# A change to a kernel

A Trainium2 kernel in Tile. Each change is traced through the code before it is run; then its result is given, and at the end why.

## The inputs

From the reference program:

~~~python
D_MODEL = 1024
BATCH = 1
SEQ = 256
DEPTH = 2
CHUNK = 64
Q_BLOCK = 128
NORM_EPS = 1e-6
RWKV_HEADS = 8
RWKV_HEAD_DIM = 64
RWKV_WIDTH = RWKV_HEADS * RWKV_HEAD_DIM
DECAY_LORA = 64
ICLR_LORA = 64
GATE_LORA = 128
DECAY_SCALE = math.exp(-0.5)
LNX_EPS = 64e-5
MLA_HEADS = 8
Q_LORA = 384
KV_LORA = 256
QK_NOPE = 64
QK_ROPE = 32
V_HEAD = 64
ROPE_THETA = 10000.0
D_FF = 2816
N_EXPERTS = 8
TOP_K = 2
D_FF_EXPERT = 3584
N_DENSE = (DEPTH + 1) // 2
N_MOE = DEPTH // 2
SHIFT_SIZES = (RWKV_WIDTH, RWKV_WIDTH, RWKV_WIDTH, DECAY_LORA, ICLR_LORA, GATE_LORA)
REST_SIZES = (Q_LORA, KV_LORA, QK_ROPE, D_MODEL, D_MODEL)
SHIFT_WIDTH = sum(SHIFT_SIZES)
IN_WIDTH = SHIFT_WIDTH + sum(REST_SIZES)
kernel_name = 'hybrid_rwkv7_mla_moe_adaln_block'
~~~

The reference program's inputs, by name, type and shape:

~~~text
x: float32 [1, 256, 1024]
c: float32 [1, 1024]
positions: int32 [1, 256]
ada_w: float32 [2, 2, 1024, 3072]
ada_b: float32 [2, 2, 3072]
norm_mix: float32 [2, 1024]
norm_ffn: float32 [2, 1024]
norm_final: float32 [1024]
w_in: float32 [2, 1024, 4512]
tshift_mu: float32 [2, 1792]
w0: float32 [2, 512]
w_up: float32 [2, 64, 512]
a0: float32 [2, 512]
a_up: float32 [2, 64, 512]
g_up: float32 [2, 128, 512]
k_k: float32 [2, 512]
k_a: float32 [2, 512]
r_k: float32 [2, 8, 64]
lnx_g: float32 [2, 512]
lnx_b: float32 [2, 512]
rwkv_out: float32 [2, 512, 1024]
q_norm: float32 [2, 384]
w_qb: float32 [2, 384, 768]
kv_norm: float32 [2, 256]
w_kvb: float32 [2, 256, 1024]
mla_out: float32 [2, 512, 1024]
w_o: float32 [2, 1024, 1024]
ffn_w1: float32 [1, 1024, 2816]
ffn_w3: float32 [1, 1024, 2816]
ffn_w2: float32 [1, 2816, 1024]
router_w: float32 [1, 1024, 8]
router_b: float32 [1, 8]
moe_w1: float32 [1, 8, 1024, 3584]
moe_w3: float32 [1, 8, 1024, 3584]
moe_w2: float32 [1, 8, 3584, 1024]
~~~

## The kernel

This version passes the check below. Parts that the changes do not touch are left out, as marked.

~~~python
import math
from contextlib import ExitStack
import numpy as np
import concourse.bass as bass
import concourse.tile as tile
from concourse import mybir
from concourse._compat import with_exitstack
import concourse._compat as _compat
def _warn_once_fixed(msg, *args, **kwargs):
    kwargs.pop("level", None)
_compat.warn_once_per_call_stack = _warn_once_fixed
_compat.log.warn_once_per_call_stack = _warn_once_fixed
# ... lines 13 to 21 left out
OP = mybir.AluOpType
AX = mybir.AxisListType
PSUM = bass.MemoryType.PSUM
DRAM = bass.MemoryType.DRAM
D = 1024
T = 256
KB = D // 128
RW = 512
NE = 8
# ... lines 31 to 36 left out
SMALL = (1, 3, 5)
PLACE = (0, 5, 1, 6, 2, 7, 3, 4)
GROUPS = ((0,), (1, 2), (3, 4), (5, 6), (7,))
NONE = 1024.0
def _consts():
    p = np.arange(128)
    both, parts, late = {}, {}, {}
# ... lines 44 to 98 left out
def _pack_params(inp):
    cols = np.empty((128, NPRM), np.float32)
    def put(key, v):
        o, w = PRM_OFF[key]
        cols[:, o:o + w] = np.asarray(v).reshape(w, 128).T
    for l in range(2):
        for n, _ in _PRM:
# ... lines 106 to 109 left out
    return cols
class Stream:
    def __init__(self, k, pool, name, raw, bufs, piece, pbufs, ahead, ppool=None, more=(), keep=0):
# ... lines 113 to 119 stand in the diff
        r = len(self.tiles)
        self.tiles.append([ap, n, None])
        for o in range(0, n, piece):
            self.units.append([key, r, o, min(piece, n - o), rep, whole, None])
        return -(-n // piece)
    def load(self, upto):
        while self.loaded < min(upto, len(self.tiles)):
            t = self.tiles[self.loaded]
            k, m = self.loaded - self.bufs, len(self.more)
            if k >= m:
                k = (k - m) % (self.bufs + self.keep) - self.bufs + m - self.keep
            if k >= m - self.keep or 0 <= k == self.loaded - self.bufs:
                raw = self.more[k]()
            else:
                raw = self.pool.tile([128, self.raw], F32, name=self.name + "r", tag=self.name + "r", bufs=self.bufs)
            dst = raw[:, :t[1]]
            if not callable(t[0]) and len(t[0].shape) == 3:
                dst = dst.rearrange("p (a b) -> p a b", a=t[0].shape[1])
            self.k.nc.sync.dma_start(dst, t[0]() if callable(t[0]) else t[0])
            t[2] = raw
            self.loaded += 1
    def used(self, u):
        if u + 1 == len(self.units) or self.units[u + 1][1] > self.units[u][1]:
            r, b, m = self.units[u][1], self.bufs, len(self.more)
            self.load(r + 1 + b + m if r < b else max(2 * b + m, r + 1 + b + self.keep))
    def splits(self, upto):
        nc = self.k.nc
        while self.split < min(upto, len(self.units)):
            u = self.units[self.split]
            _, r, o, n, rep, whole, _ = u
            self.load(r + 1)
            if not whole:
                src = self.tiles[r][2][:, o:o + n]
                hi = self.ppool.tile([128, self.piece], F32R, name=self.name + "h", tag=self.name + "h", bufs=self.pbufs)
                lo = self.ppool.tile([128, self.piece], F32R, name=self.name + "l", tag=self.name + "l", bufs=self.pbufs)
                if rep:
                    n *= 4
# ... lines 157 to 166 stand in the diff
                self.used(self.split)
            self.split += 1
    def take(self, key, a=1):
        self.load(self.bufs + len(self.more))
        u = self.units[self.pos]
        upto, left = self.pos + 1, self.ahead
        while left and upto < len(self.units) and self.units[upto][1] < u[1] + self.bufs - 1:
            left -= not self.units[upto][5]
            upto += 1
        self.splits(upto)
        assert u[0] == key, (u[0], key)
        v = "p (a b) -> p a b"
        if u[5]:
            out = self.tiles[u[1]][2][:, :u[3]].rearrange(v, a=a)
        else:
            out = tuple(x.rearrange(v, a=a) for x in u[6])
        self.pos += 1
# ... lines 184 to 189 stand in the diff
        self.tiles, self.loaded, self.pos = [], [], 0
    def add(self, key, ap):
        self.tiles.append((key, ap))
    def load(self, upto):
        while len(self.loaded) < min(upto, len(self.tiles)):
            t = self.pool.tile([128, 1024], F32, name="aw", bufs=self.bufs)
            self.k.tc.keep_in_program_order(self.k.nc.sync.dma_start(t, self.tiles[len(self.loaded)][1]))
            self.loaded.append(t)
    def take(self, key):
        self.load(self.pos + 1)
        assert self.tiles[self.pos][0] == key
        self.pos += 1
        return self.loaded[self.pos - 1]
    def taken(self):
        self.load(self.pos + self.bufs)
PACE = [[0.45, 0.75, 0.3, 0.6, 0.75], [1.0, 1.0, 1.0, 1.4, 0.9]]
AFTER = [(0, 1, 4), (0, 1, 5)] + [(1, 0, ch) for ch in range(6)]
PIN = lambda l, s, ch: (l, s, ch) in AFTER
RAW = 10
# ... lines 209 to 215 stand in the diff
        self.ctx, self.tc, self.nc, self.I, self.out = ctx, tc, tc.nc, I, out
        self.dbg = dbg or {}
    def c(self, name):
        i, o, w = CST_OFF[name]
        return getattr(self, ("cst", "cst1", "cst2")[i])[:, o:o + w]
    def p(self, *key):
        o, w = PRM_OFF[key if len(key) > 1 else key[0]]
        return self.prm[:, o:o + w]
# ... lines 224 to 233 stand in the diff
        mm(out, whi, xhi, start=start, stop=False, skip_group_check=True)
        mm(out, whi, xlo, start=False, stop=False, skip_group_check=True)
        mm(out, wlo, xhi, start=False, stop=stop, skip_group_check=True)
    def rsqrt(self, src, n, eps, scale=1.0):
        v, sp = self.nc.vector, self.small
# ... lines 239 to 242 left out
        v.tensor_scalar(m, src, scale, eps, op0=OP.mult, op1=OP.add)
        v.tensor_scalar(i, m.bitcast(I32), 1, None, op0=OP.logical_shift_right)
        v.tensor_scalar(y, i, -1.0, float(0x5F3759DF), op0=OP.mult, op1=OP.add)
        yf = y.bitcast(F32)
        for _ in range(3):
# ... lines 248 to 255 left out
    def ada(self, l, s, ch):
        v = self.nc.vector
        if (l, s) not in self.mods:
            self.mods[l, s] = (self.keep if l and s else self.wp).tile([128, 24], F32, name=f"mod{l}{s}", bufs=1)
        mod = self.mods[l, s]
        for n in range(4 * ch, 4 * ch + 4):
# ... lines 262 to 268 left out
            if one or n % 4 == 3:
                sl = slice(n if one else 4 * ch, n + 1)
                v.tensor_add(mod[:, sl], mod[:, sl], self.p("ada_b", l, s)[:, sl])
            yield 0.0
    def late(self, n=None):
        now, self.later = self.later[:n], self.later[n:] if n is not None else []
        for f in now:
            f()
    def square(self, kb, sq=None, direct=2):
# ... lines 278 to 283 left out
        if kb == 0 and added:
            sq = self.sq = self.work.tile([128, T], F32, name="sqs", tag="sqs", bufs=1)
        elif sq is None:
            sq = self.work.tile([128, T], F32, name="sq", tag="sq", bufs=3)
        act.activation(sq, self.xT[:, kb, :], AF.Square)
        if kb < added:
# ... lines 290 to 293 left out
            sq = self.sq
# ... lines 295 to 299 left out
    def first_squares(self):
        nc = self.nc
        sq, n = self.hx.tile([128, KB, T], F32R, name="hlo", tag="hlo").bitcast(F32), KB // 2
# ... lines 303 to 308 left out
        for tt in range(2):
# ... lines 310 to 319 left out
        for tt in range(2):
# ... lines 321 to 323 left out
    def modulated(self, mod, gname, l, rb, kbs, h):
# ... lines 325 to 328 left out
        sl = slice(kbs[0], kbs[-1] + 1)
        nc.vector.scalar_tensor_tensor(gs[:, sl], mod[:, 8:16][:, sl], 1.0, self.p(gname, l)[:, sl], op0=OP.add, op1=OP.mult)
        for kb in kbs:
            u = self.work.tile([128, T], F32, name="hu", tag="sq", bufs=3)
            hi, lo = h[0][kb], h[1][kb]
# ... lines 334 to 341 left out
    def unscaled(self, kb, mod, gname, l):
# ... lines 343 to 347 left out
        hi, lo = (x[:, kb, :T] for x in self.xu)
# ... lines 349 to 354 left out
    def aside(self, gen):
        k = 0
        for _ in gen:
            self.late(k)
            k = len(self.later)
            yield
    def plan(self, key, ap, nkb, ncol, piece=512):
        n = nkb * ncol
        return [(key, ap[:, o:o + min(1024, n - o)], min(1024, n - o), dict(piece=piece)) for o in range(0, n, 1024)]
    def proj(self, key, his, los, evac, nkb=KB, ncol=256, per=2, ps=None):
# ... lines 365 to 367 left out
        ps = ps.rearrange("p (a t) -> p a t", a=2)
        for k0 in range(0, nkb, per):
            whi, wlo = self.ws.take(key, per)
            for k in range(per):
                kb = k0 + k
                for b in range(nb):
                    sl = slice(b * 128, b * 128 + 128)
# ... lines 375 to 379 left out
    def setup(self):
        nc, ctx, tc, I = self.nc, self.ctx, self.tc, self.I
        self.keep = ctx.enter_context(tc.tile_pool(name="keep", bufs=1))
        self.small = ctx.enter_context(tc.tile_pool(name="small", bufs=2))
        self.work = ctx.enter_context(tc.tile_pool(name="work", bufs=2))
# ... lines 385 to 390 left out
        self.pos = self.keep.tile([128, 2], I32, name="pos")
# ... lines 392 to 395 left out
    def rotary(self):
        nc, v = self.nc, self.nc.vector
        def room(tag, dt=F32):
            return self.small.tile([128, 32], dt, name="ro" + tag, tag="rs_" + tag)
# ... lines 400 to 403 left out
        for tt in range(2):
# ... lines 405 to 423 left out
    def mix_plan(self, l):
        I, w = self.I, self.I["w_in"][l]
        tiles = {}
# ... lines 427 to 466 left out
        lo, hi = ADA_SPAN[l]
# ... lines 468 to 488 left out
    def mix(self, l, order):
        nc, tc = self.nc, self.tc
        with ExitStack() as st:
# ... lines 492 to 501 left out
            now, need = 0.0, None
            while dense or chains:
                ready = [c for c in chains if c[1] is None or c[1] in self.done]
                first = min(ready, key=lambda c: c[0], default=None)
# ... lines 506 to 528 left out
    def dense(self, l, st, order):
        nc, tc, I = self.nc, self.tc, self.I
# ... lines 531 to 545 left out
            def f(ps):
                if c == 0:
                    self.pk, self.ksq = self.e4("pk"), self.e4("ksq")
                for b in range(2):
                    j = 2 * c + b
                    shifted(self.pk[:, j, :], ps[:, b, :], 4 + j)
                    act.activation(self.ksq[:, j, :], self.pk[:, j, :], AF.Square, scale=self.p("k_k", l)[:, j:j + 1])
                if c:
                    self.done.add("k")
            return f
        def ev_r(c):
            def f(ps):
                if c == 0:
                    self.pr = self.e4("pr")
                for b in range(2):
                    shifted(self.pr[:, 2 * c + b, :], ps[:, b, :], 2 * c + b)
                if c:
                    self.done.add("r")
            return f
        def ev_v(c):
            def f(ps):
                if c == 0:
                    self.pv = self.rp.tile([128, 4, T], F32, name="pv")
                for b in range(2):
                    shifted(self.pv[:, 2 * c + b, :], ps[:, b, :], 8 + 2 * c + b)
                if c:
                    self.done.add("v")
# ... lines 573 to 575 left out
            def f(ps):
                if c == 0:
                    hg = self.hg = self.small.tile([128, 8], F32, name="hg", tag="hg")
                    v.tensor_scalar(hg, mod[:, 16:24], 0.5, None, op0=OP.mult)
                for b in range(2):
                    kb = 2 * c + b
                    v.scalar_tensor_tensor(self.xT[:, kb, :], ps[:, b, :], self.hg[:, kb:kb + 1], self.xT[:, kb, :],
                                           op0=OP.mult, op1=OP.add)
                    self.square(kb)
                    if l == 0:
                        self.unscaled(kb, self.mods[0, 1], "norm_ffn", 0)
                if l == 1:
                    self.route(c)
# ... lines 589 to 591 left out
            def f(ps):
                t = gates[x, c] = gp[0].tile([128, 2, T], F32, name="g" + x, tag="g" + x, bufs=4)
                act.activation(t, ps, AF.Tanh, scale=0.5)
            return f
        def gated(x, c):
            def f(ps):
                g = gates[x, c]
                v.scalar_tensor_tensor(g, g, 1.0, ps, op0=OP.add, op1=OP.mult)
                if c not in merged:
                    merged[c] = g
                    return
                v.tensor_add(g, g, merged[c])
                if not mhl[0]:
                    self.halves(mhl)
                for b in range(2):
                    self.split(mhl[0][2 * c + b], mhl[1][2 * c + b], g[:, b, :])
# ... lines 608 to 658 left out
        for n, units in order:
# ... lines 660 to 679 left out
            elif n == "!gates":
# ... lines 681 to 683 left out
                gp.append(gst.enter_context(tc.tile_pool(name=f"gp{l}", bufs=1, side="right", reuse_waits="tile")))
# ... lines 685 to 715 left out
        nc, I = self.nc, self.I
# ... lines 717 to 746 left out
        for tt in range(2):
# ... lines 748 to 778 left out
        pk, sq = self.pk, self.ksq
        ps = self.pr_("hn")
        sv = ps[:, :16].rearrange("p (a h) -> p a h", a=2)
        b8 = self.c("bones8").rearrange("p (j h) -> p j h", j=4)
        for tt in range(2):
# ... lines 784 to 793 left out
        kk = e4("kk")
# ... lines 795 to 811 left out
        v.scalar_tensor_tensor(ta, ta, 1.0, kk, op0=OP.add, op1=OP.mult)
        yield 1.2
        for q, sl in ((0, 1), (64, 0)):
# ... lines 815 to 819 left out
        for q, sl in ((0, 0), (64, 1)):
# ... lines 821 to 825 left out
        rk = e4("rk")
# ... lines 827 to 829 left out
        self.rk = rk
# ... lines 831 to 854 left out
        m0, m1 = (self.c("half")[:, i:i + 1] for i in range(2))
        blocks = [(p, d, 64 * (1 - p) + 32 * d) for p in range(2) for d in range(2)]
# ... lines 857 to 877 left out
        for dst, src in ((DT, Wt), (Dd, We)):
            v.transpose(dst.rearrange("p (c a t) -> p t a c", c=16, a=2), src.rearrange("p (t a c) -> p t a c", t=16, a=2))
        yield 1.2
        ps = self.pr_("Y0")
# ... lines 882 to 889 left out
        p2 = self.pr_("M0T")
# ... lines 891 to 896 left out
        ps = self.pr_("M0")
# ... lines 898 to 904 left out
        ps = self.pr_("Y1")
# ... lines 906 to 913 left out
        ps = self.pr_("T21")
# ... lines 915 to 931 left out
        for tt in range(2):
# ... lines 933 to 1072 left out
        def f(ps):
            g = self.p(gname, l)
            for b in range(b0, b0 + nb):
                x = ps[:, b - b0, :]
                sq = self.work.tile([128, T], F32, name="msq", tag="sq", bufs=3)
                act.activation(sq, x, AF.Square)
                act.activation(dst[:, 0, b, :], x, AF.Copy, scale=g[:, b:b + 1])
                v.scalar_tensor_tensor(dst[:, 1, b, :], x, g[:, b:b + 1], dst[:, 0, b, :].bitcast(F32),
                                       op0=OP.mult, op1=OP.subtract)
                def end(b=b, sq=sq):
                    for tt in range(2):
                        pe.matmul(self.ssv[:, w, tt, :], sq[:, tt * 128:tt * 128 + 128], self.c(cn),
                                  start=n == "ka" and b == 0 and tt == 0, stop=b == last, skip_group_check=True)
                self.later.append(end)
        return self.proj((l, n), his, los, f, **(dict(ncol=128, per=4) if n == "qa1" else {}))
    def keys(self, l, ch):
# ... lines 1089 to 1093 left out
        ps = [self.pj_("kv") for _ in range(2)]
        for kb in range(2):
            whi, wlo = self.ws.take((l, f"kv{ch}"))
            for tt in range(2):
                sl = slice(tt * 128, tt * 128 + 128)
# ... lines 1099 to 1108 left out
    def queries(self, l, ch):
        if ch == 0:
            self.q = self.mp.tile([128, 2, 768], F32, name="q")
        ps = self.pj_("pj").rearrange("p (a t) -> p a t", a=2)
        for kb in range(3):
            whi, wlo = self.ws.take((l, f"q{ch}"))
            for tt in range(2):
                sl = slice(tt * 128, tt * 128 + 128)
# ... lines 1117 to 1123 left out
    def attend(self, l):
        nc, I = self.nc, self.I
# ... lines 1126 to 1129 left out
        ps = self.pa_("krT")
        for tt in range(2):
# ... lines 1132 to 1156 left out
        es, eTs, qk = {}, {}, {}
# ... lines 1158 to 1176 left out
        def scores(hp, tt):
# ... lines 1178 to 1187 left out
            for a in range(2):
                act.activation(e[:, a, :nk], ps[:, a, :nk], AF.Exp, bias=mx[:, a:a + 1], scale=QK_SCALE,
                               accum_out=rs[:, a:a + 1])
# ... lines 1191 to 1193 left out
        def turned(hp, tt):
            nt = tt + 1
            pt = self.pa_("pT")
            for a in range(2):
                for kt in range(nt):
                    i = a * nt + kt
                    pe.transpose(pt[:, i * 128:i * 128 + 128], es[hp, tt][:, a, kt * 128:kt * 128 + 128], ident)
            eT = eTs[hp, tt] = mp.tile([128, 4, 128], F32, name="eT", tag="eT", bufs=2)
            act.activation(eT[:, :2 * nt, :].rearrange("p i q -> p (i q)"), pt[:, :256 * nt], AF.Copy)
        def weighed(hp, tt):
# ... lines 1204 to 1210 left out
            sl = slice(tt * 128, tt * 128 + 128)
# ... lines 1212 to 1230 left out
        I = self.I
# ... lines 1232 to 1244 left out
    def ffn_step(self, i):
        lo, hi = FFN_SPAN
        n = 4 * len(AFTER)
        return lo <= i < hi and (i - lo + 1) * n // (hi - lo) > (i - lo) * n // (hi - lo)
    def ffn(self):
# ... lines 1250 to 1253 left out
        with ExitStack() as st:
            psa = st.enter_context(tc.tile_pool(name="psacc", bufs=1, space=PSUM))
            psh = st.enter_context(tc.tile_pool(name="psh", bufs=2, space=PSUM))
            fp = st.enter_context(tc.tile_pool(name="fp", bufs=2))
# ... lines 1258 to 1263 left out
            behind = []
            ada = self.aside(x for a in AFTER for x in self.ada(*a))
            for fb in range(nfb + 1):
                if fb < nfb:
# ... lines 1268 to 1273 left out
                    for k0 in (0, 4):
                        for i in range(2):
                            whi, wlo = self.ws.take(("up", fb), 4)
# ... lines 1277 to 1283 left out
                todo = behind[:2 if last else len(behind) - 1]
                n = fb - len(behind)
                del behind[:len(todo)]
                for b0 in (0, 4):
                    ws = [self.ws.take(("down", n), 4) for i in range(len(todo))]
# ... lines 1289 to 1293 left out
                if fb < nfb:
                    sl = fp.tile([128, T], F32, name="silu")
# ... lines 1296 to 1328 left out
        ps = self.pg("sb")[:, :8]
        for kb in range(KB):
# ... lines 1331 to 1333 left out
    def route(self, c):
        act, pe = self.nc.scalar, self.nc.tensor
        x = self.xg.tile([128, 2, T], F32, name="xg", tag="xg", bufs=1)
        for b in range(2):
            kb = 2 * c + b
            act.activation(x[:, b, :], self.xT[:, kb, :], AF.Copy, scale=self.gs[:, kb:kb + 1])
        def logits():
            for b in range(2):
                kb = 2 * c + b
                pe.matmul(self.lT, self.rw[:, kb, :], x[:, b, :], start=kb == 0, stop=kb == KB - 1)
        def turn():
# ... lines 1345 to 1348 left out
            self.split(*(y[:, :, c * 256:c * 256 + 256].rearrange("p t (b d) -> p t b d", b=2) for y in self.ht), pt)
        self.later += [logits, turn]
    def route_end(self):
        self.lgT = self.work.tile([128, T], F32, name="lgT", tag="sq", bufs=3)[0:8]
        self.nc.scalar.activation(self.lgT, self.lT, AF.Copy)
    def moe(self, l):
        nc, tc, I = self.nc, self.tc, self.I
# ... lines 1356 to 1358 left out
        ef, ex, eq, es, mk = (st.enter_context(tc.tile_pool(name=n, bufs=1, reuse_waits="tile"))
                              for n in ("ef", "ex", "eq", "es", "mk"))
        self.ex, self.es, self.eq = ex, es, eq
# ... lines 1362 to 1368 stand in the diff
            pe.transpose(lv[:, tt, :], self.lgT[:, tt * 128:tt * 128 + 128], self.c("ident")[0:8, 0:8])
        rs = self.scale()
        def t28(name):
            return mk.tile([128, 2, 8], F32, name=name)
        def t21(name):
            return mk.tile([128, 2, 1], F32, name=name)
        lg, w, rank, ind = t28("lg"), t28("lw"), t28("rank"), t28("ind")
        for tt in range(2):
            v.scalar_tensor_tensor(lg[:, tt, :], lv[:, tt, :], rs[:, tt:tt + 1], self.sb, op0=OP.mult, op1=OP.add)
        self.dump("lg", lg)
        rsh = mk.tile([128, 2, 2], F32R, name="rsh")
        cmp, eq = (self.work.tile([128, T], F32, name=n, tag="sq", bufs=3)[:, :128]
                   .rearrange("p (a b c) -> p a b c", a=2, b=8) for n in ("cmp", "eq"))
        mine, other = (x.to_broadcast([128, 2, 8, 8]) for x in (lg.unsqueeze(3), lg.unsqueeze(2)))
        v.tensor_tensor(eq, other, mine, op=OP.is_equal)
        v.tensor_tensor(cmp, other, mine, op=OP.is_gt)
        v.tensor_mul(eq, eq, self.c("first").rearrange("p (a b) -> p a b", a=8).unsqueeze(1).to_broadcast([128, 2, 8, 8]))
        v.tensor_add(cmp, cmp, eq)
        v.tensor_reduce(rank, cmp, axis=AX.X, op=OP.add)
        v.tensor_scalar(ind, rank, 2.0, None, op0=OP.is_lt)
        self.split(rsh[:, 0, :], rsh[:, 1, :], rs)
        ps = self.pg("pos")
        pe.matmul(ps[:, 0:8], self.c("before"), ind[:, 0, :], start=True, stop=True)
        pe.matmul(ps[:, 8:16], self.c("ones"), ind[:, 0, :], start=True, stop=False)
        pe.matmul(ps[:, 8:16], self.c("before"), ind[:, 1, :], start=False, stop=True)
        pos = t28("place")
# ... lines 1395 to 1456 stand in the diff
            self.psy = s2.enter_context(tc.tile_pool(name="psy", bufs=1, space=PSUM))
            self.experts(ws, SMALL)
# ... lines 1459 to 1465 stand in the diff
    def room(self, i):
        if i == 2:
            return self.ef("hg")
        n = ("hhi", "hlo")[i]
        return self.hx.tile([128, KB, T], F32R, name=n, tag=n).rearrange("p k t -> p (k t)")
    def tokens(self, group, small, first=False):
# ... lines 1472 to 1475 left out
        wsl = self.ex.tile([128, 2], F32, name="wsl", tag="wsl", bufs=2)
        rooms = [self.room(e % 3) for e in group]
        n0, n1 = 64 * (group[0] in small), 128 * len(group)
# ... lines 1479 to 1481 left out
        for i, (e, x) in enumerate(zip(group, rooms)):
            if e in small:
                x = x[:, :1024].rearrange("p (k s) -> p k s", k=KB)
                hs = x[:, :, 0:64], x[:, :, 64:128]
            else:
                x = x.rearrange("p (i k s) -> p i k s", i=2, k=KB)
                hs = x[:, 0], x[:, 1]
            out[e] = x, *hs, selT[:, i, :], wsl[:, i:i + 1]
        def find(i):
            e = group[i]
            slots, x = self.c("slots"), sel[:, :, i, :]
            if e in small:
                slots, x = slots[:, :64].unsqueeze(1).to_broadcast([128, 2, 64]), x.rearrange("p t (a s) -> p t a s", a=2)
            for tt in range(2):
                v.tensor_scalar(x[:, tt], slots, self.place[:, tt, e:e + 1], None, op0=OP.is_equal)
        pk = [None]
        rsb = self.work.tile([128, T], F32, name="rsb", tag="sq", bufs=3)
        def norms():
            ps = self.pg("rsb")[:, :w]
            for n in range(4):
                pe.matmul(ps, self.rsh[:, n // 2, n % 2:n % 2 + 1].to_broadcast([128, 128]), flat[n % 2], start=n == 0, stop=n == 3)
            act.activation(rsb[:, :w], ps, AF.Copy)
        def gather(kb):
            if kb % 2 == 0:
                pk[0] = self.psy.tile([128, 512], F32, name="py0", tag=f"py{kb // 4}") if kb // 2 % 2 and first else self.pg("hg")
            ps, shift = pk[0][:, kb % 2 * T:kb % 2 * T + w], self.shift2[:, kb:kb + 1]
            for n in range(4):
                pe.matmul(ps, self.ht[n // 2][:, n % 2, kb * 128:kb * 128 + 128], flat[n % 2],
                          start=kb % 2 == 0 and n == 0, stop=n == 3, skip_group_check=True)
            v.tensor_mul(ps, ps, rsb[:, :w])
            o = 0
            for e in group:
                hi, lo = out[e][1][:, kb, :], out[e][2][:, kb, :]
                x = ps[:, o:o + 128 - 64 * (e in small)]
                o += 128 - 64 * (e in small)
                act.activation(hi, x, AF.Identity, bias=shift, scale=1.0)
                v.scalar_tensor_tensor(lo, x, shift, hi.bitcast(F32), op0=OP.add, op1=OP.subtract)
        def back(i):
            e = group[i]
            ps = self.pg("selT")
            for tt in range(2):
                pe.transpose(ps[:, tt * 128:tt * 128 + 128], sel[:, tt, i, :].bitcast(F32), self.c("ident"))
            act.activation(selT[:, i, :], ps[:, :T], AF.Copy)
# ... lines 1525 to 1561 stand in the diff
            _, self.regs = self.nc.values_load_multi_w_load_instructions(
                self.numbers[0:1, 1:8], engines=[mybir.EngineType.SP], min_val=0, max_val=NE - 1,
                skip_runtime_bounds_check_because="each is the number of the one expert with this rank among eight")
        return self.regs[e - 1]
    def experts(self, ws, small):
# ... lines 1567 to 1598 stand in the diff
            return a
        def turned(now, spare=False):
            e, f, a = now
            pt = self.pg("aT")
            if e in small:
                for i in range(2):
                    for k in range(4):
                        o = i * 256 + k * 64
                        pe.matmul(pt[:, o:o + 64], a[i][:, k * 128:k * 128 + 128], self.c("sum2"), start=True, stop=True)
                z = self.work.tile([128, T], F32, name="ez", tag="sq", bufs=3)
                tc.keep_in_program_order(act.activation(z, pt[:, :T], AF.Silu))
# ... lines 1610 to 1616 stand in the diff
                pe.transpose(pt[:, k * 128:k * 128 + 128], a[:, k * 128:k * 128 + 128], self.c("ident"))
            if spare:
                t = self.room(0)
                ahi, alo = t[:, :512], t[:, 512:1024]
            else:
                ahi = self.ex.tile([128, 512], F32R, name="eahi", tag="eahi", bufs=1)
                alo = self.ex.tile([128, 512], F32R, name="ealo", tag="ealo", bufs=1)
            self.split(ahi, alo, pt)
            return ahi, alo
        def down(e, f, aT, py, then=None):
# ... lines 1627 to 1641 stand in the diff
                    y = self.ef().rearrange("p (i c n) -> p i c n", i=2, c=2)
                if last and p == 1:
                    self.split(y[:, 0, 0, :], y[:, 1, 0, :], py[0])
                if last and p == 2:
                    back(e, 0, y, selT)
                    back(e, 2, y, selT)
            if last:
                self.split(y[:, 0, 1, :], y[:, 1, 1, :], py[1])
                back(e, 4, y, selT)
                back(e, 6, y, selT)
                self.late()
                for kb in range(KB):
                    self.turn_out(kb)
            elif ends:
                def weighed(c):
                    if e in small:
                        act.activation(y[:, 0, c, :], py[c], AF.Copy, scale=wsl)
                        v.scalar_tensor_tensor(y[:, 1, c, :], py[c], wsl, y[:, 0, c, :].bitcast(F32),
                                               op0=OP.mult, op1=OP.subtract)
                    else:
                        self.split(y[:, 0, c, :], y[:, 1, c, :], py[c])
                for c in range(2):
                    self.todo.append(lambda c=c: weighed(c))
                for kk in range(0, KB, 2):
                    self.todo.append(lambda kk=kk: back(e, kk, y, selT))
        def back(e, kk, y, selT):
            ps = self.pg("sct").rearrange("p (a t) -> p a t", a=2)
            for a in range(2):
                n = (kk + a) % 4 * 128
                for j in range(2):
                    pe.matmul(ps[:, a, :], y[:, j, kk // 4, n:n + 128], selT, start=a == 0 and j == 0, stop=j == 1,
                              skip_group_check=True)
            if e == NE - 1:
                self.late()
            for a in range(2):
                kb = kk + a
                v.scalar_tensor_tensor(self.xT[:, kb, :], ps[:, a, :], self.gate2[:, kb:kb + 1], self.xT[:, kb, :],
                                       op0=OP.mult, op1=OP.add)
                if e == NE - 1:
                    if kb == 0:
                        self.sums = self.pshh.tile([128, 512], F32, name="ph", tag="pmoe_w1")
                    self.square(kb, direct=4)
        behind, hg = None, self.tokens(GROUPS[0], small, True)
# ... lines 1685 to 1691 stand in the diff
                now = [e, f, a]
# ... lines 1693 to 1699 stand in the diff
        pe, act = self.nc.tensor, self.nc.scalar
        if kb == 0:
            self.fin = [self.pshh.tile([128, 512], F32, name="fo", tag="pmoe_w3") for _ in range(2)]
        if kb == 4:
            self.fin += [self.psy.tile([128, 512], F32, name="fo", tag="py0"), self.pshh.tile([128, 512], F32, name="fo", tag="pmoe_w1")]
        o = self.es.tile([128, 2048], F32, name="er", tag="er", bufs=RAW)[:, :T]
        act.activation(o, self.xT[:, kb, :], AF.Copy, scale=self.p("norm_final")[:, kb:kb + 1])
# ... lines 1707 to 1710 left out
        self.later.append(turn)
    def final(self):
        rs = self.scale()
        for q in range(2):
            for tt in range(2):
                o = self.es.tile([128, 2048], F32, name="er", tag="er", bufs=RAW)[:, :512]
                if tt:
                    self.nc.vector.tensor_scalar(o, self.fin[2 * q + tt], rs[:, tt:tt + 1], None, op0=OP.mult)
                else:
                    self.nc.scalar.activation(o, self.fin[2 * q + tt], AF.Copy, scale=rs[:, tt:tt + 1])
                (self.nc.sync, self.nc.scalar)[tt].dma_start(self.out[tt * 128:tt * 128 + 128, q * 512:q * 512 + 512], o)
    def run(self, stop=None):
        tc = self.tc
        self.setup()
        self.hx = self.ctx.enter_context(tc.tile_pool(name="hx", bufs=1, side="right"))
        with ExitStack() as st:
# ... lines 1727 to 1734 left out
            first = self.small.tile([128, 2], F32, name="first", tag="mx")
# ... lines 1736 to 1753 left out
def tiled(w, n):
    L, kk, nn = w.shape
# ... lines 1756 to 1764 left out
def layout(inputs):
# ... lines 1766 to 1768 left out
    first = [1536, 512, 768, 0, 256, 1024, 1280, 2176, 1792]
    first += [3488 + 256 * i for i in range(4)] + [2464 + 256 * i for i in range(4)]
    a_in = np.concatenate([tiled(w_in[:, :, o:o + 256], 256) for o in first], 1)
    a = {
# ... lines 1773 to 1798 left out
        "moe_w1": expert_up(n["moe_w1"][0]),
        "moe_w3": expert_up(n["moe_w3"][0]),
        "moe_w2": expert_down(n["moe_w2"][0]),
    }
    up = np.stack([tiled(n[w], 128)[0] for w in ("ffn_w1", "ffn_w3")])
    a["ffn_up"] = up.reshape(2, 22, 128, 2, 512).transpose(1, 3, 2, 0, 4).reshape(22, 2, 128, 1024)
    return {k: c(x) for k, x in a.items()}
# ... lines 1806 to 1812 stand in the diff
    out = nc.dram_tensor("out_0_dram", (T, D), F32, kind="ExternalOutput").ap()
    with tile.TileContext(nc) as tc:
        tile_kernel(tc, I, out)
    r = _run(nc, [{f"in_{k}_dram": a for k, a in arrays.items()}], core_ids=[0])
    return np.asarray(r.results[0]["out_0_dram"])[None]
~~~

## The check

Each version is built for the chip and then run in the instruction-level simulator with its race detector on. The run must end, and the outputs must be finite and agree with the reference within bounds. A version can fail by a data race, a semaphore race, a deadlock, NaN or inf, wrong values, a read of memory that it has not written, or a refusal by the build. The simulator fills memory that was never written with NaN and refuses most reads of bytes that still belong to an earlier tile. Tile gives a tile its slot at its first write; tiles of one tag take their slots in the order in which the code first writes them, while other ready work may be reordered; a deadlock over slots is found when the kernel is built.

## Change 1, to the kernel above

~~~diff
--- before.py
+++ after.py
@@ -113,7 +113,6 @@
         self.k, self.pool, self.ppool, self.name = k, pool, ppool or pool, name
         self.raw, self.bufs, self.piece, self.pbufs, self.ahead = raw, bufs, piece, pbufs, ahead
         self.more, self.keep = more, keep
-        self.aside = lambda r: False
         self.tiles, self.units, self.loaded, self.split, self.pos = [], [], 0, 0, 0
     def add(self, key, ap, n, piece=None, rep=None, whole=False):
         piece = n if whole else piece or self.piece
@@ -157,10 +156,6 @@
                     src = src.rearrange("p (a b) -> p a b", b=rep).unsqueeze(2).to_broadcast([128, n // (4 * rep), 4, rep])
                     self.k.split(hi[:, :n].rearrange("p (a r b) -> p a r b", r=4, b=rep),
                                  lo[:, :n].rearrange("p (a r b) -> p a r b", r=4, b=rep), src)
-                elif self.aside(r):
-                    m = n - POOLED
-                    self.k.split(hi[:, :n], lo[:, :m], src, m)
-                    self.k.nc.gpsimd.tensor_sub(lo[:, m:n], src[:, m:], hi[:, m:n].bitcast(F32))
                 else:
                     self.k.split(hi[:, :n], lo[:, :n], src)
                 u[6] = hi[:, :n], lo[:, :n]
@@ -184,6 +179,54 @@
         return out
     def taken(self):
         self.used(self.pos - 1)
+class Tiles:
+    def __init__(self, k, pool, bufs, ppool, more, keep):
+        self.k, self.pool, self.bufs, self.ppool, self.more, self.keep = k, pool, bufs, ppool, more, keep
+        self.tiles, self.loaded, self.pos, self.upper, self.lower = [], 0, 0, 0, 0
+    def add(self, key, ap, n):
+        self.tiles.append([key, ap, n, None, None, None])
+    def load(self, upto):
+        while self.loaded < min(upto, len(self.tiles)):
+            t = self.tiles[self.loaded]
+            k, m = self.loaded - self.bufs, len(self.more)
+            if k >= m:
+                k = (k - m) % (self.bufs + self.keep) - self.bufs + m - self.keep
+            if k >= m - self.keep or 0 <= k == self.loaded - self.bufs:
+                t[3] = self.more[k]()
+            else:
+                t[3] = self.pool.tile([128, 2048], F32, name="er", tag="er", bufs=self.bufs)
+            self.k.nc.sync.dma_start(t[3], t[1]() if callable(t[1]) else t[1])
+            self.loaded += 1
+    def used(self, r):
+        b, m = self.bufs, len(self.more)
+        self.load(r + 1 + b + m if r < b else max(2 * b + m, r + 1 + b + self.keep))
+    def splits(self, upper, lower):
+        nc = self.k.nc
+        while self.upper < min(upper, len(self.tiles)):
+            t = self.tiles[self.upper]
+            self.load(self.upper + 1)
+            t[4] = self.ppool.tile([128, 2048], F32R, name="eh", tag="eh", bufs=3)
+            nc.scalar.activation(t[4][:, :t[2]], t[3][:, :t[2]], AF.Copy)
+            self.upper += 1
+        while self.lower < min(lower, len(self.tiles)):
+            t = self.tiles[self.lower]
+            t[5] = self.ppool.tile([128, 2048], F32R, name="el", tag="el", bufs=2)
+            nc.vector.tensor_sub(t[5][:, :t[2]], t[3][:, :t[2]], t[4][:, :t[2]].bitcast(F32))
+            if t[2] == 2048:
+                self.used(self.lower)
+            self.lower += 1
+    def take(self, key):
+        self.load(self.bufs + len(self.more))
+        p = self.pos
+        self.splits(p + 3, p + 2)
+        t = self.tiles[p]
+        assert t[0] == key, (t[0], key)
+        self.pos += 1
+        cut = [slice(i * 512, i * 512 + 512) for i in range(4)]
+        return [(t[4][:, c], t[5][:, c]) if c.stop <= t[2] else t[3][:, c] for c in cut]
+    def taken(self):
+        if self.tiles[self.pos - 1][2] < 2048:
+            self.used(self.pos - 1)
 class Ahead:
     def __init__(self, k, bufs):
         self.k, self.bufs, self.pool = k, bufs, None
@@ -209,7 +252,6 @@
 ADA_SPAN = [(0, 37), (10, 33)]
 FFN_DIRECT = 8
 FFN_SPAN = 6, 42
-POOLED = 384
 MM = 0.109
 class K:
     def __init__(self, ctx, tc, I, out, dbg):
@@ -224,10 +266,8 @@
     def dump(self, name, ap):
         if name in self.dbg:
             self.nc.gpsimd.dma_start(self.dbg[name], ap)
-    def split(self, hi, lo, src, n=None):
+    def split(self, hi, lo, src):
         self.nc.scalar.activation(hi, src, AF.Copy)
-        if n:
-            src, hi = src[:, :n], hi[:, :n]
         self.nc.vector.tensor_sub(lo, src, hi.bitcast(F32))
     def mm3(self, out, whi, wlo, xhi, xlo, start, stop):
         mm = self.nc.tensor.matmul
@@ -1362,7 +1402,7 @@
         self.ef = lambda n="ey": ef.tile([128, 2 * D], F32R, name=n, tag=n)
         ws = self.expert_stream([lambda n=n: self.ef(n).bitcast(F32) for n in ("ey", "hg", "x0", "x1")], 2)
         ws.load(ws.bufs + len(ws.more))
-        ws.splits(4)
+        ws.splits(3, 2)
         ps = self.pg("lg")
         lv = ps[:, :16].rearrange("p (a e) -> p a e", a=2)
         for tt in range(2):
@@ -1395,62 +1435,61 @@
         v.tensor_scalar(pos, ind, -NONE, NONE, op0=OP.mult, op1=OP.add)
         v.tensor_add(pos, pos, ps[:, :16].rearrange("p (a e) -> p a e", a=2))
         comb = t28("comb")
-        placeS, combS, cap = t28("placeS"), t28("combS"), mk.tile([128, 8], F32, name="cap")
+        placeS, cap = t28("placeS"), mk.tile([128, 8], F32, name="cap")
         self.numbers, self.regs = mk.tile([1, 8], I32, name="numbers"), None
         mxc = mk.tile([1, 1], I32, name="mxc")
-        def weights():
-            d, p1, p2 = t21("d"), t21("p1"), t21("p2")
-            ohs, ms = [], []
-            for r in range(2):
-                m, oh = t21(f"m{r}"), t28(f"oh{r}")
-                v.tensor_scalar(oh, rank, float(r), None, op0=OP.is_equal)
-                v.tensor_mul(w, oh, lg)
-                v.tensor_reduce(m, w, axis=AX.X, op=OP.add)
-                ohs.append(oh)
-                ms.append(m)
+        d, p1, p2 = t21("d"), t21("p1"), t21("p2")
+        ohs, ms = [t28("oh0"), t28("oh1")], [t21("m0"), t21("m1")]
+        def best(r):
+            v.tensor_scalar(ohs[r], rank, float(r), None, op0=OP.is_equal)
+            v.tensor_mul(w, ohs[r], lg)
+            v.tensor_reduce(ms[r], w, axis=AX.X, op=OP.add)
+        def shares():
             v.tensor_sub(d, ms[1], ms[0])
             act.activation(d, d, AF.Exp)
             v.tensor_scalar(p1, d, 1.0, None, op0=OP.add)
             v.reciprocal(p1, p1)
+        def weights():
             v.tensor_mul(p2, d, p1)
             v.tensor_mul(comb, ohs[0], p1.to_broadcast([128, 2, 8]))
             v.tensor_mul(w, ohs[1], p2.to_broadcast([128, 2, 8]))
             v.tensor_add(comb, comb, w)
             self.dump("comb", comb)
-        def arranged():
-            n, rk = mk.tile([128, 8], F32, name="n"), mk.tile([128, 8], F32, name="rk")
+        n, rk, num = mk.tile([128, 8], F32, name="n"), mk.tile([128, 8], F32, name="rk"), mk.tile([1, 8], F32, name="num")
+        gt, eq, self.perm = (mk.tile([128, 8, 8], F32, name=x) for x in ("gt2", "eq2", "perm"))
+        mine, other = (x.to_broadcast([128, 8, 8]) for x in (rk.unsqueeze(2), rk.unsqueeze(1)))
+        def counted():
             ps = self.pg("cnt")
-            pe.matmul(ps[:, 0:8], self.c("ones"), ind[:, 0, :], start=True, stop=False)
-            pe.matmul(ps[:, 0:8], self.c("ones"), ind[:, 1, :], start=False, stop=True)
+            for tt in range(2):
+                pe.matmul(ps[:, 0:8], self.c("ones"), ind[:, tt, :], start=tt == 0, stop=tt == 1)
             v.tensor_copy(n, ps[:, 0:8])
             v.tensor_copy(rk, n)
             v.memset(rk[:, 0:1], NONE)
-            gt, eq, perm = (self.work.tile([128, T], F32, name=x, tag="sq", bufs=3)[:, :64].rearrange("p (a b) -> p a b", a=8)
-                            for x in ("gt", "eq", "perm"))
-            mine, other = (x.to_broadcast([128, 8, 8]) for x in (rk.unsqueeze(2), rk.unsqueeze(1)))
+        def compared():
             v.tensor_tensor(eq, other, mine, op=OP.is_equal)
             v.tensor_tensor(gt, other, mine, op=OP.is_gt)
             v.tensor_mul(eq, eq, self.c("first").rearrange("p (a b) -> p a b", a=8))
+        def ranked():
             v.tensor_add(gt, gt, eq)
             v.tensor_reduce(rk, gt, axis=AX.X, op=OP.add)
-            v.tensor_tensor(perm, rk.unsqueeze(1).to_broadcast([128, 8, 8]),
-                            self.c("place").unsqueeze(2).to_broadcast([128, 8, 8]), op=OP.is_equal)
-            v.tensor_mul(gt[0:1], perm[0:1], self.c("index")[0:1].unsqueeze(1).to_broadcast([1, 8, 8]))
-            num = mk.tile([1, 8], F32, name="num")
+            v.tensor_tensor(self.perm, other, self.c("place").unsqueeze(2).to_broadcast([128, 8, 8]), op=OP.is_equal)
+        def numbered():
+            v.tensor_mul(gt[0:1], self.perm[0:1], self.c("index")[0:1].unsqueeze(1).to_broadcast([1, 8, 8]))
             v.tensor_reduce(num, gt[0:1], axis=AX.X, op=OP.add)
             v.tensor_copy(self.numbers, num)
-            for x, y in ((pos, placeS), (comb, combS)):
-                for tt in range(2):
-                    v.tensor_mul(eq, perm, x[:, tt, :].unsqueeze(1).to_broadcast([128, 8, 8]))
-                    v.tensor_reduce(y[:, tt, :], eq, axis=AX.X, op=OP.add)
+        def placed(tt):
+            v.tensor_mul(eq, self.perm, pos[:, tt, :].unsqueeze(1).to_broadcast([128, 8, 8]))
+            v.tensor_reduce(placeS[:, tt, :], eq, axis=AX.X, op=OP.add)
+            self.place = placeS
+        def capped():
             v.tensor_scalar(cap, rk, float(NE - len(SMALL)), -64.0, op0=OP.is_ge, op1=OP.mult)
             v.tensor_scalar(cap, cap, 128.0, None, op0=OP.add)
             v.tensor_sub(n[0:1], n[0:1], cap[0:1])
             v.tensor_reduce(num[:, 0:1], n[0:1], axis=AX.X, op=OP.max)
-            v.tensor_scalar(num[:, 0:1], num[:, 0:1], 0.0, None, op0=OP.max)
-            v.tensor_copy(mxc, num[:, 0:1])
-            self.place, self.comb = placeS, combS
-        self.todo, self.pending, self.rsh = [], [weights, arranged], rsh
+            v.tensor_scalar(mxc, num[:, 0:1], 0.0, None, op0=OP.max)
+        self.todo = [lambda: best(0), lambda: best(1), shares, weights, counted, compared, ranked, numbered,
+                     lambda: placed(0), lambda: placed(1), capped]
+        self.calls, self.slow, self.rsh = 0, [], rsh
         self.comb, self.place, self.gate2, self.shift2 = comb, pos, mod[:, 16:24], mod[:, 0:8]
         with ExitStack() as s2:
             self.pshh = s2.enter_context(tc.tile_pool(name="pshh", bufs=2, space=PSUM))
@@ -1459,7 +1498,7 @@
             self.final()
             over = nc.values_load(mxc, min_val=0, max_val=256)
             with tc.If(over > 0):
-                self.place, self.comb = pos, comb
+                self.place, self.perm = pos, None
                 v.tensor_sub(pos, pos, cap.unsqueeze(1).to_broadcast([128, 2, 8]))
                 self.experts(self.expert_stream(sorted_=False), ())
                 self.final()
@@ -1525,37 +1564,42 @@
             ps = self.pg("wsl")
             for tt in range(2):
                 pe.matmul(ps[:, 0:8], sel[:, tt, i, :].bitcast(F32), self.comb[:, tt, :], start=tt == 0, stop=tt == 1)
-            v.tensor_copy(wsl[:, i:i + 1], ps[:, e:e + 1])
+            if self.perm is None or e == 0:
+                v.tensor_copy(wsl[:, i:i + 1], ps[:, e:e + 1])
+            else:
+                v.scalar_tensor_tensor(ps[:, 8:16], ps[:, 0:8], 1.0, self.perm[:, e, :], op0=OP.mult, op1=OP.mult,
+                                       accum_out=wsl[:, i:i + 1])
         some = range(len(group))
-        self.todo += [lambda i=i: find(i) for i in some]
-        self.todo += [norms] + [lambda kb=kb: gather(kb) for kb in range(KB)]
+        todo = [lambda i=i: find(i) for i in some]
+        todo += [norms] + [lambda kb=kb: gather(kb) for kb in range(KB)]
         if first:
-            self.step(len(self.todo))
-        now, self.pending = self.pending, []
-        self.todo += now[:1] + [lambda i=i: back(i) for i in some] + now[1:]
+            for f in todo:
+                f()
+            todo = []
+        self.slow += todo + [lambda i=i: back(i) for i in some]
         return out
     def step(self, n=1):
-        for f in self.todo[:n]:
-            f()
-        del self.todo[:n]
+        for _ in range(n):
+            self.calls += 1
+            if self.todo:
+                self.todo.pop(0)()
+            elif self.slow and (n > 1 or self.calls % 3 == 0):
+                self.slow.pop(0)()
     def expert_stream(self, more=(), keep=0, sorted_=True):
         I, nf = self.I, DFE // 512
-        ws = Stream(self, self.es, "e", 2048, RAW, 1024, 4, 3, self.eq, more, keep)
+        ws = Tiles(self, self.es, RAW, self.eq, more, keep)
         seq = [(e, f) for e in range(NE) for f in range(nf)]
-        small = []
         def add(w, e, f):
             for i in range(2):
-                if e in SMALL and sorted_:
-                    small.append(len(ws.tiles))
                 at = lambda i=i: I[w][bass.ds(self.order(e), 1), f, i].rearrange("a p n -> (a p) n")
-                ws.add((w, e, f), at if e and sorted_ else I[w][e, f, i], 2048)
+                whole = sorted_ and e in SMALL and i and w == "moe_w1"
+                ws.add((w, e, f), at if e and sorted_ else I[w][e, f, i], 1024 if whole else 2048)
         for x, y in zip(seq + [None], [None] + seq):
             if x:
                 add("moe_w1", *x)
                 add("moe_w3", *x)
             if y:
                 add("moe_w2", *y)
-        ws.aside = lambda r: r in small
         return ws
     def order(self, e):
         if self.regs is None:
@@ -1567,32 +1611,39 @@
         nc, tc, I = self.nc, self.tc, self.I
         v, act, pe = nc.vector, nc.scalar, nc.tensor
         nf = DFE // 512
+        def mm(ps, e, x, w, start, stop):
+            if e not in small:
+                self.mm3(ps, *x, *w, start, stop)
+            elif isinstance(w, tuple):
+                pe.matmul(ps, x[0], w[0], start=start, stop=False, skip_group_check=True)
+                pe.matmul(ps, x[0], w[1], start=False, stop=stop, skip_group_check=True)
+            else:
+                pe.matmul(ps, x[0].bitcast(F32), w, start=start, stop=stop, skip_group_check=True)
         def up(e, f, behind):
             x, hi, lo, selT, wsl = hg[e]
             hps, n = [], 0
             for w in ("moe_w1", "moe_w3"):
                 ps = self.pshh.tile([128, 512], F32, name="ph", tag="p" + w)
-                for k0 in range(0, 8, 2):
-                    whi, wlo = ws.take((w, e, f), 2)
-                    if k0 == 4:
-                        self.late()
-                    self.step()
-                    for k in range(2):
+                for k0 in (0, 4):
+                    blocks = ws.take((w, e, f))
+                    for k in range(4):
+                        if k % 2 == 0:
+                            if k0 == 4 and k == 0:
+                                self.late()
+                            self.step()
                         kb = k0 + k
-                        if e in small:
-                            pe.matmul(ps, x[:, kb, :], whi[:, k, :], start=kb == 0, stop=False, skip_group_check=True)
-                            pe.matmul(ps, x[:, kb, :], wlo[:, k, :], start=False, stop=kb == 7, skip_group_check=True)
-                        else:
-                            self.mm3(ps, hi[:, kb, :], lo[:, kb, :], whi[:, k, :], wlo[:, k, :], start=kb == 0, stop=kb == 7)
-                    n += 1
-                    if behind and n == (2 if behind[0] in small else 4):
-                        behind[2] = turned(behind)
+                        mm(ps, e, (x[:, kb, :],) if e in small else (hi[:, kb, :], lo[:, kb, :]), blocks[k], kb == 0, kb == 7)
+                        if k % 2:
+                            n += 1
+                            if behind and n == (2 if behind[0] in small else 4):
+                                behind[2] = turned(behind)
+                    ws.taken()
                 hps.append(ps)
             a = self.ex.tile([128, 512], F32, name="ea", tag="ea", bufs=1)
             if e in small:
                 b = self.ex.tile([128, 512], F32R, name="eb", tag="eahi", bufs=1).bitcast(F32)
-                v.tensor_copy(a, hps[0])
-                v.tensor_copy(b, hps[1])
+                act.activation(a, hps[0], AF.Copy)
+                act.activation(b, hps[1], AF.Copy)
                 return a, b
             tc.keep_in_program_order(act.activation(a, hps[0], AF.Silu))
             v.scalar_tensor_tensor(a, a, wsl, hps[1], op0=OP.mult, op1=OP.mult)
@@ -1610,7 +1661,7 @@
                 v.tensor_mul(z, z, pt[:, T:])
                 t = self.ex.tile([128, 512], F32R, name="ealo", tag="ealo", bufs=1)
                 t4, z = t.rearrange("p (k i s) -> p k i s", k=4, i=2), z.rearrange("p (k s) -> p k s", k=4)
-                v.tensor_copy(t4[:, :, 0, :], z)
+                act.activation(t4[:, :, 0, :], z, AF.Copy)
                 v.tensor_sub(t4[:, :, 1, :], z, t4[:, :, 0, :].bitcast(F32))
                 return t
             for k in range(4):
@@ -1627,15 +1678,13 @@
             selT, wsl = hg[e][3:]
             ends, last = f == nf - 1, e == NE - 1 and f == nf - 1
             for p in range(4):
-                whi, wlo = ws.take(("moe_w2", e, f), 2)
+                if p % 2 == 0:
+                    blocks = ws.take(("moe_w2", e, f))
                 for j in range(2):
                     c, kk = (p // 2, p % 2 * 2 + j) if ends else (j, p)
-                    sl, first, stop = slice(kk * 128, kk * 128 + 128), f == 0 and kk == 0, ends and kk == 3
-                    if e in small:
-                        pe.matmul(py[c], aT[:, sl], whi[:, j, :], start=first, stop=False, skip_group_check=True)
-                        pe.matmul(py[c], aT[:, sl], wlo[:, j, :], start=False, stop=stop, skip_group_check=True)
-                    else:
-                        self.mm3(py[c], aT[0][:, sl], aT[1][:, sl], whi[:, j, :], wlo[:, j, :], start=first, stop=stop)
+                    sl = slice(kk * 128, kk * 128 + 128)
+                    x = (aT[:, sl],) if e in small else (aT[0][:, sl], aT[1][:, sl])
+                    mm(py[c], e, x, blocks[p % 2 * 2 + j], f == 0 and kk == 0, ends and kk == 3)
                 if then and p == 0:
                     then[2] = turned(then, True)
                 if ends and p == 1:
@@ -1685,7 +1734,7 @@
         for e in range(NE):
             g = [e in x for x in GROUPS].index(True)
             if e and e == GROUPS[g][0]:
-                self.step(len(self.todo))
+                self.step(len(self.todo) + len(self.slow))
             py = [self.psy.tile([128, 512], F32, name=f"py{c}", tag=f"py{c}") for c in range(2)]
             for f in range(nf):
                 a = up(e, f, behind)
@@ -1693,7 +1742,7 @@
                 if behind:
                     down(*behind, pyb, now if e == NE - 1 and f == nf - 1 else None)
                 behind, pyb = now, py
-                if e == GROUPS[g][-1] and f == nf - 4 and e < NE - 1:
+                if e == GROUPS[g][-1] and f == (3 if e == 0 else 0) and e < NE - 1:
                     hg = {**hg, **self.tokens(GROUPS[g + 1], small)}
         down(*behind, pyb)
     def turn_out(self, kb):
@@ -1806,7 +1855,7 @@
 def kernel(**inputs):
     import concourse.bacc as _bacc
     from concourse.bass_utils import run_bass_kernel_spmd as _run
-    nc = _bacc.Bacc("TRN2", target_bir_lowering=False, num_devices=1)
+    nc = _bacc.Bacc("TRN2", target_bir_lowering=False, num_devices=1, dynamic_dma_scratch_size=8192)
     arrays = layout(inputs)
     I = {k: nc.dram_tensor(f"in_{k}_dram", a.shape, mybir.dt.from_np(a.dtype), kind="ExternalInput").ap()
          for k, a in arrays.items()}
~~~

### Trace

1. The diff, hunk by hunk.
- `Stream`: `aside` and the pooled split are removed, along with `POOLED` and the `n` argument of `K.split`.
- New class `Tiles`: raw tag "er" (10 slots plus 4 `more`, keep 2), "eh" [128,2048] x3, "el" [128,2048] x2; `take` returns four 512-column blocks.
- `moe`: `ws.splits(3, 2)`. `weights` and `arranged` are cut into eleven closures in `self.todo`; `self.pending` goes, `self.calls` and `self.slow` come. `combS` goes; "gt2", "eq2" and "perm" join `mk`.
- The overflow branch sets `self.perm = None`.
- `tokens`: `back` forms `wsl` through `perm`; with `first`, find/norms/gather run at once and `back` goes to `self.slow`.
- `step`: one `todo` item per call; `slow` only when `todo` is empty and every third call.
- `expert_stream`: 1024-column split for the second moe_w1 half of small experts.
- `experts`: `mm`, `up`, `turned` and `down` use 512-column blocks and more ScalarE copies; the flush covers `slow`; `tokens` is called at f = 3 for e = 0 and at f = 0 otherwise.
- `Bacc` gets `dynamic_dma_scratch_size=8192`.

2. Space. "eh" and "el" were 4 x 4096 + 4 x 4096 = 32768 bytes per partition; they become 3 x 8192 + 2 x 8192 = 40960, growth 8192. The Trainium skill's SBUF page puts the descriptor scratch at 16 KiB per partition, so 8192 gives back 8192. `mk` gains 3 x 256 bytes and loses 64 for `combS`, net 704. Other pools are left out, so the total cannot be formed.

3. "eh" and "el" rings. At `take` p, `self.splits(p + 3, p + 2)` gives eh to p+2 and el to p+1. First trip: `splits(3, 2)` has made eh 0, 1, 2 and el 0, 1, and `take` 0 adds nothing. At `take` 1, eh 3 replaces eh 0 and el 2 replaces el 0; the matmuls of tile 0 stand earlier in the code. A middle trip, p = 20: eh 22 replaces eh 19, el 21 replaces el 19, both already consumed. At the end `min(upper, len(self.tiles))` stops the loops. The rings hold.

4. Raw ring with a half-split tile. Could tile p's raw bytes be reused before the fp32 matmuls read `t[3][:, c]`? For a 1024 tile at p, `take(p)` lowers p+1, a 2048 tile, so `used(p + 1)` loads up to count p+14, which includes index p+12. In a 12-slot period that index can take the slot of p, ahead in program text of the raw matmuls. A tile's release depends on all its accessors, so a DMA into that slot waits for those matmuls, and they need neither that DMA nor el p+2. It costs time but shows no cycle in the printed lines. `taken` then calls `used(p)`, which is already satisfied.

5. Registers. Does `order(e)` read `self.numbers` before it is written? Expert 0 precedes expert 1 by 4 + 6*6 = 40 tiles, so index 40 is the first with `at`. Loading count 41 needs r + 13 >= 41, so r = 28, lowered at `take` 27. `numbered` is eighth in `self.todo`, and `up(0, 0)` makes eight `step` calls over tiles 0 to 3. `v.tensor_copy(self.numbers, num)` stands well before it.

6. The queue `self.todo`. Its order is best(0), best(1), shares, weights, counted, compared, ranked, numbered, placed(0), placed(1), capped. Each input has an earlier writer: `ms` before `shares`, `ohs` before `weights`, `rk` and `n` from `counted`, `perm` from `ranked`. `eq` is reused by `placed` only after `compared` and `ranked` have read it. `numbered` writes `gt[0:1]` after `ranked` reduced `gt`. The closures agree among themselves.

7. Writer and reader of `wsl` for expert 0. The only printed writer is in `back(i)`: `v.tensor_copy(wsl[:, i:i + 1], ps[:, e:e + 1])`, taken for `e == 0`. Before the change, eight steps popped [weights, back(0), arranged], so back(0) ran at the second step of `up(0, 0)`.

Now `tokens(GROUPS[0], small, True)` runs `for f in todo: f()` over find, norms and the gathers, then `self.slow += todo + [lambda i=i: back(i) for i in some]`. `back(0)` sits in `slow`.

8. Does anything pop it before the first read? `for e in range(NE)` at e = 0 skips the flush because of `if e and ...`. `up(0, 0)` has two weights, two takes each, and steps at k = 0 and 2, which is eight calls, all with n = 1:
- calls 1 to 4: best(0), best(1), shares, weights;
- calls 5 to 8: counted, compared, ranked, numbered.
Each call finds `self.todo` non-empty, so the `elif self.slow` arm is never reached. Three items remain afterwards. `self.late()` runs `self.later`, not `slow`, and `turned(behind)` is skipped because `behind` is None.

9. The end of `up(0, 0)`. `SMALL` is (1, 3, 5), so expert 0 skips the early `return a, b` and reaches `v.scalar_tensor_tensor(a, a, wsl, hps[1], op0=OP.mult, op1=OP.mult)`. Its `wsl` is the [128,1] slice that `tokens` handed out and nothing has written. In `up(0, 1)`, calls 9 to 11 pop placed(0), placed(1) and capped; call 12 satisfies `calls % 3 == 0` and finally runs `back(0)`. That is a whole f-block after the read. Tile orders accesses by the traced code, so the later write becomes write-after-read and is not pulled ahead. Lines 1472 to 1475 and 1479 to 1481 are left out, but the printed `wsl = self.ex.tile(...)` only creates the tile, and its value depends on `comb`, which did not exist in time for any earlier write.

10. Later groups. Group 1 queues 2 + 1 + 8 + 2 = 13 items at e = 0, f = 3; the flush `self.step(len(self.todo) + len(self.slow))` before e = 1 drains what remains, since n > 1 opens the `slow` arm. Their `wsl` and `selT` are in time. Only the first group, with no flush, is exposed.

11. Operands. In `back` the product reads `ps[:, 0:8]` from PSUM and `self.perm` from SBUF, one PSUM tensor input, and writes fp32. `mm` pairs `x[0].bitcast(F32)` with fp32 raw weights. The copies moved to ScalarE read PSUM or SBUF, which that engine may do. None is refused by a stated rule.

12. Weighing. The raw-ring reuse in step 4 has a line that orders it; the unseen space total stays a small risk. The `wsl` read in step 9 is certain on every schedule and comes with the first expert's first block. Its bytes were never written, so any NaN would be a consequence of that read. The forecast is a read of unwritten memory, met at the gate multiplication of `up(0, 0)`.

Verdict before the run: it reads memory that it has not written, or goes out of bounds (chance of passing: 4 in 100).

### Result

The version read memory that it had not written, or went out of bounds.

~~~text
RuntimeError: Attempt to read data for sbuf tensor wsl_9989 (id: 1568) accessed memory that's potentially conflicting with
  - wl_9714 (line 153, id: 1503)
~~~

## Trying a fix

Step 9 names this read: `wsl_9989` (id 1568) is expert 0's gate operand, unwritten when `up(0, 0)` multiplies by it; `wl_9714` (id 1503, line 153) is the bytes' earlier tile. `back(0)` must follow `weights` within the first eight `step` calls.

~~~diff
--- before.py
+++ after.py
@@ -1576,6 +1576,7 @@
             for f in todo:
                 f()
-            todo = []
-        self.slow += todo + [lambda i=i: back(i) for i in some]
+            self.todo[4:4] = [lambda i=i: back(i) for i in some]
+        else:
+            self.slow += todo + [lambda i=i: back(i) for i in some]
         return out
     def step(self, n=1):
~~~

`back(0)` becomes the fifth entry, after `weights`, so `wsl` is written before the gate product. `numbered` moves to call 9, still far ahead of `take` 27. In the overflow pass the empty queue gives `back(0)` at the first call. No tile is added. Remaining risks are the accumulated `wsl` of later experts, unseen space, and a fault that the first one hid. Chance of passing: 82 in 100.

The patched version passed the check.

The run confirms that `back(0)` at call 5 supplies `wsl` before the gate product, and that nothing hidden behind the first fault fails the check; the patched version was not run on a chip. The patch cures the fault by program order alone: the gate product now waits for the write that it needs. It gives up only the low priority of the first group's `back`; later groups keep `slow`. The output does not show whether the overflow pass ran. No other place needs mending.

## Why change 1 failed

A value must be computed by a closure that is popped before the code of its first reader. Tile orders accesses by the traced code, so it cannot pull a later write ahead of an earlier read. The rule comes from the message and the stated check. Before the change `pending` placed `back(0)` between `weights` and `arranged`, at the second call of `up(0, 0)`. A chip would be harmed too (not run): the code scales expert 0's first block by leftover bytes.

The trace in hindsight. The forecast was right. Steps 7 to 9 decided it, and step 8's count of eight calls against eleven items stands when recounted. Three statements need correction. Step 1 lets `slow` be popped only when `todo` is empty and on every third call, one item a call: with n > 1 `step` takes up to n items and needs no third call, as step 10 uses. Step 9, "That is a whole f-block after the read": the read follows call 8 and `back(0)` runs at call 12, four of the eight calls of `up(0, 1)`, so half a block. Step 12, "Its bytes were never written": the tile was not written, but its bytes had held an earlier tile. Step 2 left the space total open; the runs show that it fits. Step 9 noted left-out lines of `tokens`; the message bears out that they write no `wsl`. The raw-ring doubt of step 4 is eased by the patched version passing with the same `Tiles` code.

To carry over. When deferred closures are moved to a lower-priority queue, count the pops before the first reader of each tile they write, especially for the first group, which has no flush before it.
